# A change to a kernel

A Trainium2 kernel in raw Bass. Each change is traced through the code before it is run; then its result is given, and at the end why.

## The inputs

From the reference program:

~~~python
D_MODEL = 1024
BATCH = 1
SEQ = 256
DEPTH = 2
N_HEADS = 16
N_KV_HEADS = 4
HEAD_DIM = D_MODEL // N_HEADS
GROUP = N_HEADS // N_KV_HEADS
QKV_DIM = (N_HEADS + 2 * N_KV_HEADS) * HEAD_DIM
ROT_DIM = HEAD_DIM // 4
ROPE_THETA = 500000.0
MOBA_BLOCK = 256
MOBA_TOPK = 3
MOBA_QCHUNK = 16
SWA_WINDOW = 128
D_FF = 3584
N_EXPERTS = 8
TOP_K = 2
PLE_DIM = 256
LN_EPS = 1e-5
N_EVEN = (DEPTH + 1) // 2
N_ODD = DEPTH // 2
DN_HEADS = 4
DN_HEAD_DIM = 128
DN_WIDTH = DN_HEADS * DN_HEAD_DIM
DN_CONV = 4
DN_CHUNK = 64
SWA_HEADS = 8
SWA_HEAD_DIM = 64
SWA_WIDTH = SWA_HEADS * SWA_HEAD_DIM
DILATED_CONFIGS = ((128, 1), (512, 4), (2048, 16))
ATTN_BLOCK = 128
ROPE_DIM = SWA_HEAD_DIM // 4
D_MIX = DN_WIDTH + SWA_WIDTH
IN_SPLITS = (3 * DN_WIDTH, DN_WIDTH, DN_HEADS, DN_HEADS, SWA_WIDTH, SWA_WIDTH, SWA_WIDTH)
IN_WIDTH = sum(IN_SPLITS)
D_FF_2 = 2816
FFN_CONV = 3
NORM_EPS = 1e-6
_drawn_inputs = setup_inputs
def setup_inputs(seed=0):
    out = dict(first_inputs(seed))
    for name, value in second_inputs(seed + 1).items():
        if name != "x":
            out[name + "_2"] = value
    return out
def setup_inputs(seed=0):
    import zlib
    import numpy as np
    out = dict(_drawn_inputs(seed))
    spreads = {}
    factors = {'sinks': 5.671, 'post_ffn_norm_2': 3.32}
    for name, (base, spread) in spreads.items():
        noise = np.random.default_rng([zlib.crc32(name.encode()), seed]).standard_normal(out[name].shape)
        drawn = base * np.exp(spread * noise) if base else spread * noise
        out[name] = __import__('jax').numpy.asarray(drawn.astype(out[name].dtype))
    for name, factor in factors.items():
        out[name] = (out[name] * factor).astype(out[name].dtype)
    return out
~~~

## The kernel

This version passes the check below. Parts that the changes do not touch are left out, as marked.

~~~python
from contextlib import ExitStack
import numpy as np
import concourse.bass as bass
from concourse import mybir
F32R = mybir.dt.float32r
F32 = mybir.dt.float32
I32 = mybir.dt.int32
ALU = mybir.AluOpType
ACT = mybir.ActivationFunctionType
AXX = mybir.AxisListType.X
P = 128
S = 256
NT = S // P
DM = 1024
KC = DM // P
NHEAD = 16
DH = 64
# ... lines 18 to 22 left out
RAW = 6
# ... lines 24 to 40 left out
    def both(rule):
        return np.concatenate([rule(q0 - k0), rule(q1 - k1)], axis=1)
# ... lines 43 to 74 left out
    at, cols, n = {}, [], 0
    for name, a in parts.items():
        a = np.asarray(a, dtype=np.float32)
        at[name] = (n, a.shape[1])
# ... lines 79 to 87 left out
        self.turn, self.marked, self.seen = None, None, 0
# ... lines 89 to 94 left out
        self.events, self.turn = events, turn
    def __enter__(self):
        self.events.turn, self.events.marked = self.turn, {}
# ... lines 98 to 102 left out
        ev.turn = ev.marked = None
# ... lines 104 to 107 left out
        self.sem = events.ctx.enter_context(events.nc.semaphore(self.name)) if step else None
# ... lines 109 to 111 left out
    def mark(self, *key):
        self.n += self.step or 1
        if self.ev.marked is not None:
            self.ev.marked[self] = self.ev.marked.get(self, 0) + (self.step or 1)
            self.ev.plan.in_loop.add((self.name, key))
        self.ev.plan.value[self.name, key] = self.n
        return self.sem, self.step
    def at(self, *key):
        value = self.ev.plan.value
        v = value[self.name, key] if self.ev.plan.counted else value.get((self.name, key), 1)
        if self.counts:
            self.ev.seen = max(self.ev.seen, v + (self.ev.turn is None and (self.name, key) in self.ev.plan.in_loop)
                               * (NE - 1) * self.ev.plan.per.get(self.name, 0))
        if self.ev.turn is not None:
            return self.sem, v + self._turns()
        if (self.name, key) in self.ev.plan.in_loop:
            v += (NE - 1) * self.ev.plan.per.get(self.name, 0)
        return self.sem, v
# ... lines 130 to 143 left out
    def mark(self, *key):
        use = 1
        for before, n in self.ev.plan.opens.get(self.name, ()):
            if before < self.ev.seen:
                use = max(use, n)
        self.ev.plan.value[self.name, key] = use
        if self.ev.marked is not None:
            self.ev.plan.in_loop.add((self.name, key))
        return self.sem, 1
def build_program(nc, A, plan, debug=None):
    cst_np, cst_at = constants()
    NC = cst_np.shape[1]
    with ExitStack() as ctx:
        def sb(name, shape, dt=F32):
            return ctx.enter_context(nc.sbuf_tensor(name, shape, dt))
# ... lines 159 to 162 left out
        X = sb("X", [P, NT, DM])
        R = sb("R", [P, NT, DM])
        xT = [sb(f"xT_{part}", [P, KC, S], F32R) for part in ("hi", "lo")]
        aT = [sb(f"aT_{part}", [P, KC, S], F32R) for part in ("hi", "lo")]
# ... lines 167 to 169 left out
        msk = sb("msk", [P, 1024])
# ... lines 171 to 176 left out
        def carve(start, shapes):
# ... lines 178 to 185 left out
                out[name] = ap
                at += n
# ... lines 188 to 198 stand in the diff
        diag = R[:, 0, 0:NT * P].rearrange("p (t n) -> p t n", n=P)
        dn["vb"] = Rf[:, 0:1024].rearrange("p (a n) -> p a n", n=P)
        dn["kbg"] = Rf[:, 1024:1536].rearrange("p (a n) -> p a n", n=P)
        dn["kdec"] = Rf[:, 1536:2048].rearrange("p (a n) -> p a n", n=P)
# ... lines 203 to 218 left out
        bank = [ctx.enter_context(nc.psum_tensor(f"bank{b}", [P, 512], F32)) for b in range(8)]
# ... lines 220 to 222 left out
        ident, ones = C("ident"), C("ones")
        used = [0]
        def sm(*shape):
            n = int(np.prod(shape))
            ap = small[:, used[0]:used[0] + n]
            used[0] += n
            if len(shape) > 1:
                letters = "abcd"[:len(shape)]
                ap = ap.rearrange("p (" + " ".join(letters) + ") -> p " + " ".join(letters),
                                  **{c: s for c, s in zip(letters[1:], shape[1:])})
            return ap
        cos1, sin1 = sm(NT, 8), sm(NT, 8)
# ... lines 235 to 241 stand in the diff
        m1, m2, w1, w2 = sm(NT), sm(NT), sm(NT), sm(NT)
        memb, gates, posx = sm(NT, NE), sm(NT, NE), sm(NT, NE + 1)
        pcol, pcol2, gcol = sm(NT), sm(NT), sm(NT)
        flag_f = sm(1)
        tick = sm(9)
# ... lines 247 to 250 left out
        nsink = sm(NHEAD)
# ... lines 252 to 264 left out
            E.groups = Groups(ev, "groups", 1)
# ... lines 266 to 272 left out
        M = events("")
# ... lines 274 to 282 left out
        mask_in = ev.new("mask_loaded", 16)
# ... lines 284 to 287 left out
        probs, roped, maxed, exped = ev.new("probs"), ev.new("roped"), ev.new("maxed"), ev.new("exped")
# ... lines 289 to 293 left out
        def overflow_done():
            return V.free[3].at("ovf", "own", "sc", 1, 1)
        wo_halves = [("wo", t, nb, 2 * nb + t, (nb, t)) for nb in range(2) for t in range(NT)]
        y_halves = [("y", t, nb, 2 * t + nb, (t, nb)) for t in range(NT) for nb in range(2)]
# ... lines 298 to 304 stand in the diff
                    yield from [(("wo", L, i), "wu_out", (L - 2, i)) for i in range(4)]
                if L == 1:
                    yield (("experts",), None, None)
# ... lines 308 to 332 left out
        TURN = len(EXPERT)
        assert TURN % RAW == 0 and TURN % SPLIT == 0
        unit_at, n = {}, 0
        for key, arr, idx in stream_order():
# ... lines 337 to 344 left out
        after = expert_base + NE * TURN
# ... lines 346 to 359 left out
        def index(key, base=None):
            return unit_at[key] if base is None else base + order.index(key)
        order = [k for k, _, _ in EXPERT]
        def unit(E, pe, key, base=None):
# ... lines 364 to 372 left out
        def split_hi(E, ac, i):
            src = wait_loaded(E, ac, i)
# ... lines 375 to 384 left out
        def ahead(E, split, eng, key, base=None):
# ... lines 386 to 400 left out
        block = ctx.enter_context(nc.Block())
        @block.sync
        def _(sp):
            sp.dma_start(Rf, A["xT"].rearrange("p c n -> p (c n)")).then_inc(*first_x.mark())
            for key, arr, idx in stream_order():
                if key == ("experts",):
# ... lines 407 to 419 left out
                    with sp.Fori(0, NE) as e:
                        with ev.loop(e):
                            for j, (ekey, earr, eidx) in enumerate(EXPERT):
                                i = expert_base + j
                                sem, v = M.lo.at("unit", expert_base + (j - RAW) % TURN)
# ... lines 425 to 434 left out
                src = A[arr][idx] if len(idx) > 1 else A[arr][idx[0]]
# ... lines 436 to 440 left out
        def _(gp):
# ... lines 442 to 446 left out
            def load_vec(v):
                s = v % VSLOTS
                if v >= VSLOTS:
                    old = v - VSLOTS
                    if old >= 8:
                        gp.wait_ge(*x_ready.at(2, "mix" if old == 8 else "ffn", 1))
                    elif old % 2 == 0:
                        gp.wait_ge(*vec_used.at(old))
                    else:
                        gp.wait_ge(*x_ready.at(old // 4, "mix" if old % 4 == 1 else "ffn", 1))
                gp.dma_start(vec[:, s, :], A["vecs"][v]).then_inc(*vecs[s].mark())
            def load_mask(n):
                gp.dma_start(msk[:, :], A["masks"][n]).then_inc(*mask_in.mark())
            def load_layer(L):
                gp.wait_ge(*params.last())
# ... lines 462 to 464 left out
            gp.dma_start(cst[:, :], A["cst"]).then_inc(*consts.mark())
            load((pos_i[:, :], A["positions"], ("pos",)), (sinks, A["sinks"], ("sinks",)))
            load_mask(0)
            gp.wait_ge(*params.last())
            load((X[:, :, :], A["x"].rearrange("(t p) d -> p t d", p=P), ("X",)),
                 (alog, A["alog"], ("alog",)), (dtb, A["dtb"], ("dtb",)), (wr[:, :, :], A["wr"], ("wr",)))
# ... lines 471 to 477 stand in the diff
                gp.wait_ge(*params.last())
# ... lines 479 to 482 left out
            load_layer(2)
# ... lines 484 to 490 stand in the diff
                    load_mask(3)
                    gp.wait_ge(*x_ready.at(2, "ffn", 1))
                    load_layer(3)
            if debug:
                k = 0
                for L, w in debug["dump"]:
                    gp.wait_ge(*x_ready.at(L, w, 1))
                    gp.dma_start(A["dbg"][k].rearrange("(t p) d -> p t d", p=P), X[:, :, :]).then_inc(*stored.mark("dbg", k))
                    k += 1
        @block.tensor
        def _(pe):
            def open_bank(E, b):
                before, n = E.free[b].opened(E.groups)
                if before:
                    pe.wait_ge(E.free[b].sem, n)
                return bank[b]
            def transposes(stage, ready, scaled=False):
                for t in range(NT):
                    pe.wait_ge(*ready(t))
                    for g in range(2):
                        o = open_bank(M, 2 * t + g)
                        for c in range(4):
                            dst, src = o[:, c * P:(c + 1) * P], X[:, t, (4 * g + c) * P:(4 * g + c + 1) * P]
# ... lines 514 to 528 left out
            def part(name, L, units, n, lhs, b0, i, t):
                key = (units, L, 2 * n + i)
                u = unit(M, pe, key)
                o = open_bank(M, b0 + t) if i == 0 else bank[b0 + t]
                for kc in range(4 * i, 4 * i + 4):
                    mm = mm3(o[:, :], [a[:, kc, t * P:(t + 1) * P] for a in lhs],
                             [w[:, (kc % 4) * 512:(kc % 4 + 1) * 512] for w in u], kc == 0, kc == KC - 1)
                last = (name, L, n, t) if i else ("unit",) + key
                if i or t:
                    mm.then_inc(*M.groups.mark(*last))
                if t:
                    released(M, unit_at[key], *last)
            def linear(name, L, blocks, lhs, units=None):
                for n in range(blocks):
                    for i in range(2):
                        for t in range(NT):
                            part(name, L, units or name, n, lhs, (2 * n) % 4, i, t)
            def features(o, key_a, key_b, cols, name_a, names_b):
                for i, key in enumerate((key_a, key_b)):
                    u = unit(M, pe, key)
                    for half in range(2):
                        for m in range(2):
                            for kc in range(4 * i, 4 * i + 4):
                                c0 = (kc % 4) * 512 + cols(half, m)
                                mm = mm3(o[half][:, m * S:(m + 1) * S], [w[:, c0:c0 + P] for w in u],
                                         [a[:, kc, :] for a in xT], kc == 0 and m == 0, kc == KC - 1, lone=False)
                        if i == 1:
                            mm.then_inc(*M.groups.mark(*names_b[half]))
                    if i == 0:
                        mm.then_inc(*M.groups.mark(*name_a))
# ... lines 559 to 612 stand in the diff
                        if stage[0] < 2:
                            pe.wait_ge(*M.free[2 * t + g].at("xT", stage, t, g))
# ... lines 615 to 652 left out
                nc.tensor.matmul(o[:, 0:NE], C("before"), memb[:, 0, :], start=True, stop=True)
                nc.tensor.matmul(o[:, NE:2 * NE], ones, memb[:, 0, :], start=True, stop=False)
                nc.tensor.matmul(o[:, NE:2 * NE], C("before"), memb[:, 1, :], start=False, stop=True)
# ... lines 656 to 698 left out
                def turn(f):
                    pe.wait_ge(*E.free[5 + 2 * (f % 2)].at(tag, "h", f))
                    o = open_bank(E, 2 + f % 2)
                    for c in range(4):
                        mm = nc.tensor.transpose(o[:, c * P:(c + 1) * P], moe["h"][:, f % 2, c * P:(c + 1) * P], ident)
                    mm.then_inc(*E.groups.mark(tag, "tr", f))
# ... lines 705 to 738 left out
            def delta(L):
# ... lines 740 to 864 left out
                for t in range(NT):
# ... lines 866 to 869 left out
                    mm.then_inc(*M.groups.mark("oT", L, t))
            for L in range(2):
# ... lines 872 to 875 left out
                else:
# ... lines 877 to 888 stand in the diff
                if L == 0:
# ... lines 890 to 912 left out
                for nb in range(2):
                    for t in range(NT):
                        o = open_bank(M, 4 + 2 * nb + t)
                        for kc in range(2):
                            mm = nc.tensor.matmul(o[:, :], pT[:, kc, t * P:(t + 1) * P],
                                                  u[:, kc * DM + nb * 512:kc * DM + (nb + 1) * 512],
                                                  start=(kc == 0), stop=(kc == 1))
                        mm.then_inc(*M.groups.mark("pp", L, nb, t))
                released(M, unit_at["pp", L], "pp", L, 1, 1)
            for L in range(2, 4):
                keep_warm(WARM_PLE if L == 2 else WARM_RMS, 0 if L == 2 else 6)
# ... lines 924 to 936 stand in the diff
                dense_ffn(L)
        @block.scalar
        def _(ac):
            def wait_self(E=M):
                ac.wait_ge(*E.act.last())
            def walk(*key):
                ahead(M, split_hi, ac, key)
            def copy_T(stage, L):
                for t in range(NT):
                    for g in range(2):
                        if L < 2:
                            ac.wait_ge(*M.groups.at("tx", stage, t, g))
                            src = bank[2 * t + g][:, :].rearrange("p (c n) -> p c n", n=P)
                        else:
                            ac.wait_ge(*M.free[2 * t + g].at("xT", stage, t, g))
                            src = turned_in[:, 2 * t + g, :, :]
                        nc.scalar.copy(xT[0][:, 4 * g:4 * g + 4, t * P:(t + 1) * P], src) \
                            .then_inc(*M.act.mark("xT", stage, t, g))
            def block_out(name, L, n, b0, dst, scale=1.0):
                for t in range(NT):
# ... lines 957 to 1003 stand in the diff
            def sum_squares(L, which, src, ready):
                if M.act.n:
                    wait_self()
                for t in range(NT):
                    ac.wait_ge(*ready(t))
# ... lines 1009 to 1013 left out
            def half_squares(L, which, halves):
                wait_self()
                for name, t, nb, b, key in halves:
                    ac.wait_ge(*M.groups.at(name, L, *key))
                    nc.scalar.activation(junk[:, t, nb * 512:(nb + 1) * 512], bank[b][:, :], ACT.Square,
                                         accum_out=ss[:, t, nb:nb + 1]).then_inc(*M.act.mark("sq", L, which, nb, t))
                root(L, which, ss[:, :, 0], 1.0 / DM, C("rms_eps"))
            def dense_act(L):
                n = FFN_STEPS[L]
                for s in range(n):
# ... lines 1024 to 1037 left out
                    for half, buf in enumerate((ffn["cbg"], ffn["cbv"])):
                        ac.wait_ge(*M.groups.at("gu", L, s, half))
                        for m in range(2):
                            c = half * 22 + 2 * s + m
                            ins = nc.scalar.activation(buf[:, s % 2, m, :], bank[b + half][:, m * S:(m + 1) * S], ACT.Identity,
                                                       bias=fcw[:, c, 3:4], scale=fcw[:, c, 2:3])
# ... lines 1044 to 1060 left out
            def experts(E, tag, base):
                def walk(*key):
                    ahead(E, split_hi, ac, key, base)
# ... lines 1064 to 1077 left out
                def turned(f):
                    ac.wait_ge(*E.groups.at(tag, "tr", f))
                    if f >= 2:
                        ac.wait_ge(*E.groups.at(tag, "dn", f - 2))
                    nc.scalar.copy(hTe[0][:, f % 2, :], bank[2 + f % 2][:, :]).then_inc(*E.act.mark(tag, "hTe", f))
# ... lines 1083 to 1100 left out
            def delta(L):
# ... lines 1102 to 1158 left out
                for t in range(NT):
                    ac.wait_ge(*M.free[t].at("grow", L, t))
                    for h in range(DN_H):
                        ins = nc.scalar.activation(dn["gam"][:, t * DN_H + h, :], dn["gam"][:, t * DN_H + h, :], ACT.Exp,
                                                   bias=ngc[:, t, h:h + 1])
# ... lines 1164 to 1188 left out
                nc.scalar.activation(rn8, ss, ACT.Sqrt, bias=C("rms_eps"), scale=1.0 / P).then_inc(*M.act.mark("ort", L))
                block_out("in", L, 6, 2, att["qn"][:, :, 1024:1536])
                for t in range(NT):
                    ac.wait_ge(*M.groups.at("oT", L, t))
                    nc.scalar.copy(aT[0][:, 0:4, t * P:(t + 1) * P], bank[t][:, :].rearrange("p (c n) -> p c n", n=P)) \
                        .then_inc(*M.act.mark("oT", L, t))
            M.ev.seen = V.ev.seen = 0
            ac.wait_ge(*first_x.at())
            nc.scalar.copy(xT[0][:, :, :], Rf.rearrange("p (c n) -> p c n", n=S)).then_inc(*M.act.mark("xT", "first"))
# ... lines 1198 to 1201 left out
            nc.scalar.activation(sin1, red, ACT.Sin).then_inc(*angles_done.mark("sin"))
            ac.wait_ge(*angles.at("cos"))
            nc.scalar.activation(cos1, ang, ACT.Sin).then_inc(*angles_done.mark("cos"))
            ac.wait_ge(*params.at("sinks"))
# ... lines 1206 to 1214 stand in the diff
                copy_T((L, "mix"), L)
                if L == 0:
                    dense_act(0)
                else:
                    ac.wait_ge(*params.at("wr"))
                    nc.scalar.copy(wr_s[0][:, :, :], wr[:, :, :]).then_inc(*M.act.mark("wr"))
                    ac.wait_ge(*decided.at("m"))
                    nc.scalar.activation(w2, w2, ACT.Exp).then_inc(*M.act.mark("w2"))
# ... lines 1223 to 1237 left out
                for nb in range(2):
                    walk("pg", L, 2 * nb)
                    for t in range(NT):
                        b = (2 * nb + t) % 4
                        ac.wait_ge(*M.groups.at("pg", L, nb, t))
                        nc.scalar.activation(att["sg"][:, 2 * nb + t, :], bank[b][:, :], ACT.Sigmoid).then_inc(*M.free[b].mark("pg", L, nb, t))
                    walk("pg", L, 2 * nb + 1)
            for L in range(2, 4):
                sum_squares(L, "in", X, lambda t: x_ready.at(*((1, "ple", t) if L == 2 else (2, "ffn", t))))
                copy_T((L, "in"), L)
# ... lines 1248 to 1255 stand in the diff
                walk("wo", L, 3)
                sum_squares(L, "pre", X, lambda t: x_ready.at(L, "mix", t))
# ... lines 1258 to 1262 left out
        def _(ve):
# ... lines 1264 to 1268 left out
            def chain(ins, E=M, *key):
                step(ins, E, *key)
                sync(E)
            def walk(*key):
                ahead(M, split_lo, ve, key)
            def rest_T(stage, L):
                for t in range(NT):
                    for g in range(2):
                        ve.wait_ge(*M.groups.at("tx", stage, t, g))
                        ve.wait_ge(*M.act.at("xT", stage, t, g))
                        cols = slice(t * P, (t + 1) * P)
                        hi = xT[0][:, 4 * g:4 * g + 4, cols].bitcast(F32)
                        dst = xT[1][:, 4 * g:4 * g + 4, cols]
                        if L < 2:
                            V_.tensor_tensor(dst, bank[2 * t + g][:, :].rearrange("p (c n) -> p c n", n=P), hi, ALU.subtract) \
                                .then_inc(*M.free[2 * t + g].mark("xT", stage, t, g))
# ... lines 1285 to 1287 left out
            def vec_row(v):
                s = v % VSLOTS
                ve.wait_ge(vecs[s].sem, 16 * (v // VSLOTS + 1))
                return vec[:, s, :]
            def rope(L, blocks, h0, h1, cos, sin):
                n_h = h1 - h0
                for t in range(NT):
                    for name, n, b in blocks:
                        ve.wait_ge(*M.free[b + t].at(name, L, n, t))
                    q = (att["qn"] if L < 2 else qk2)[:, t, h0 * DH:h1 * DH].rearrange("p (h d) -> p h d", d=DH)
                    x1, x2 = q[:, :, 0:8], q[:, :, 8:16]
                    c = cos[:, t, :].unsqueeze(1).to_broadcast([P, n_h, 8])
                    s = sin[:, t, :].unsqueeze(1).to_broadcast([P, n_h, 8])
                    tm = [att["tmp"][:, i, 0:n_h, :] for i in range(4)]
                    step(V_.tensor_tensor(tm[0], x1, c, ALU.mult))
                    step(V_.tensor_tensor(tm[1], x2, s, ALU.mult))
                    step(V_.tensor_tensor(tm[2], x2, c, ALU.mult))
# ... lines 1305 to 1353 stand in the diff
                        take(t, nb)
                        step(V_.bn_stats(st6[:, t, nb, :], R[:, t, nb * 512:(nb + 1) * 512]))
# ... lines 1356 to 1510 left out
                        V_.tensor_tensor(r, r, bank[2 * t + nb][:, :], ALU.add).then_inc(*E.free[2 * t + nb].mark(tag, which, "sc", t, nb))
# ... lines 1512 to 1515 left out
                def walk(*key):
                    ahead(E, split_lo, ve, key, base)
# ... lines 1518 to 1749 left out
            chain(V_.tensor_tensor(ang, ang, rnd, ALU.subtract))
            V_.tensor_scalar(ang, ang, PI, -PI, ALU.min, ALU.max).then_inc(*angles.mark("cos"))
            ve.wait_ge(*params.at("sinks"))
            chain(V_.tensor_scalar(nsink, sinks, -1.0, None, ALU.mult))
            ve.wait_ge(*angles_done.at("cos"))
# ... lines 1755 to 1766 stand in the diff
                                            bank[b][:, :], ALU.mult, ALU.add).then_inc(*M.free[b].mark(name, L, nb, t))
                    ve.wait_ge(*M.free[b].at(name, L, nb, t))
                def take_wo(t, nb):
                    if t == 0:
                        walk("wo", L, 2 * nb)
# ... lines 1772 to 1781 left out
                if L == 1:
                    ve.wait_ge(*M.act.at("wr"))
                    V_.tensor_tensor(wr_s[1][:, :, :], wr[:, :, :], wr_s[0][:, :, :].bitcast(F32), ALU.subtract).then_inc(*wsmall.mark("wr"))
# ... lines 1785 to 1826 left out
            for L in range(2, 4):
                pre_norm(L, "in", "in")
                if L == 3:
# ... lines 1830 to 1836 stand in the diff
                pre_norm(L, "mix", "pre")
                walk("wo", L, 3)
# ... lines 1839 to 1841 left out
def layout(a):
# ... lines 1843 to 1850 left out
    def paired(g, u):
        lead, n = g.shape[:-2], g.shape[-1] // 256
        k = len(lead)
        both = np.stack([w.reshape(lead + (2, 4, P, n, 256)) for w in (g, u)], axis=-2)
        both = both.transpose(tuple(range(k)) + (k + 3, k, k + 2, k + 1, k + 4, k + 5))
# ... lines 1856 to 1876 left out
    for L in range(2):
        rowsv += [np32("ln_mix_g")[L], np32("ln_mix_b")[L], np32("ln_ffn_g")[L], np32("ln_ffn_b")[L]]
    for L in range(2):
# ... lines 1880 to 1887 left out
    for name, src in (("wu_eg", "w_exp_gate"), ("wu_eu", "w_exp_up")):
# ... lines 1889 to 1924 left out
~~~

## The check

Each version is built for the chip and then run in the instruction-level simulator with its race detector on. The run must end, and the outputs must be finite and agree with the reference within bounds. A version can fail by a data race, a semaphore race, a deadlock, NaN or inf, wrong values, a read of memory that it has not written, or a refusal by the build. The simulator fills memory that was never written with NaN and refuses most reads of bytes that still belong to an earlier tile.

## Change 1, to the kernel above

~~~diff
--- before.py
+++ after.py
@@ -188,11 +188,10 @@
             assert at <= ARENA, at
             return out
         att = carve(0, [("qn", (NT, 1536)), ("kd", (NT, 4, 2, DH)), ("qT", (8, S)), ("kT", (4, S)),
-                        ("pt", (2, 384)), ("tmp", (4, 20, 8))])
+                        ("pt", (2, 384)), ("tmp", (4, 20, 8)), ("pr", (2, 2, 384))])
         qk2 = vec
-        for name, t in (("s", 0), ("pr", 1)):
-            att[name] = att["qn"][:, t, 0:768].rearrange("p (i n) -> p i n", i=2)
         Rf = R[:, :, :].rearrange("p t d -> p (t d)")
+        att["s"] = Rf[:, 0:1536].rearrange("p (i e n) -> p i e n", i=2, e=2)
         att["sg"] = Rf.rearrange("p (a n) -> p a n", n=512)
         dn = carve(0, [("cv", (12, S)), ("z", (NT, 512)), ("gB", (N_DN, P)), ("bB", (N_DN, P)),
                        ("gam", (N_DN, P)), ("kb", (DN_H, S)), ("DT", (N_DN, P)), ("Xl", (N_DN, P))])
@@ -235,7 +234,7 @@
         ang, red, rnd = sm(NT, 8), sm(NT, 8), sm(NT, 8)
         pos_f = sm(NT)
         sinks = sm(NHEAD)
-        nmax, rsum, esink, rden = sm(2, 2), sm(2, 2), sm(2, 2), sm(2, 2)
+        nmax, rsum, esink, rden = sm(2, 2, 2), sm(2, 2, 2), sm(2, 2, 2), sm(2, 2, 2)
         st6, mv, sd, rstd = sm(NT, 2, 6), sm(NT, 2), sm(NT), sm(NT)
         ss = sm(NT, DN_H)
         lg, lg2, oh1, oh2, sc8 = sm(NT, NE), sm(NT, NE), sm(NT, NE), sm(NT, NE), sm(NT, NE)
@@ -298,7 +297,7 @@
         def stream_order():
             for L in range(4):
                 if L < 2:
-                    yield from [(("qkv", L, i), "wu_qkv", (L, i)) for i in range(6)]
+                    yield from [(("qkv", L, i), "wu_qkv", (L, i)) for i in (4, 5, 0, 1, 2, 3)]
                     yield from [(("wo", L, i), "wu_o", (L, i)) for i in range(4)]
                 else:
                     yield from [(("in", L, i), "wu_in", (L - 2, i)) for i in range(14)]
@@ -471,7 +470,7 @@
             load_vec(0)
             load_vec(1)
             for L in range(2):
-                gp.wait_ge(*maxed.at(L, NHEAD - 1))
+                gp.wait_ge(*M.free[1].at("sc", L, 15))
                 load_mask(1 if L == 0 else 3)
                 load_vec(4 * L + 2)
                 load_vec(4 * L + 3)
@@ -484,7 +483,7 @@
             for L in (2, 3):
                 gp.wait_ge(*inverse.at(L, LEVELS - 1, "LT", 1))
                 load_mask(2)
-                gp.wait_ge(*maxed.at(L, 7))
+                gp.wait_ge(*M.free[1].at("sc", L, 7))
                 load_vec(2 * L + 4)
                 load_vec(2 * L + 5)
                 if L == 2:
@@ -559,54 +558,108 @@
                         released(M, unit_at[key], *name_a)
                     else:
                         released(M, unit_at[key], *names_b[1])
-            def attention(L, heads, kchunk, out0):
-                def scores(h):
-                    j, lo = h // 2, DH * (h % 2)
-                    o = open_bank(M, 4 + h % 2)
-                    q = att["qT"][lo:lo + DH, j, :]
-                    k = att["kT"][lo:lo + DH, kchunk(h), :]
-                    nc.tensor.matmul(o[:, 0:P], q[:, 0:P], k[:, 0:P], start=True, stop=True)
-                    nc.tensor.matmul(o[:, P:3 * P], q[:, P:S], k[:, :], start=True, stop=True) \
-                        .then_inc(*M.groups.mark("sc", L, h))
-                def turn(h):
-                    pe.wait_ge(*probs.at(L, h))
-                    o = open_bank(M, 6 + h % 2)
+            def scores(L, p, kc):
+                b = 4 * (1 - p % 2)
+                o = [open_bank(M, b + e) for e in range(2)]
+                for t in range(NT):
+                    for e in range(2):
+                        q = att["qT"][DH * e:DH * (e + 1), p, t * P:(t + 1) * P]
+                        k = att["kT"][DH * e:DH * (e + 1), kc, 0:(t + 1) * P]
+                        mm = nc.tensor.matmul(o[e][:, t * P:(2 * t + 1) * P], q, k, start=True, stop=True)
+                        if t == 1:
+                            mm.then_inc(*M.groups.mark("sc", L, 2 * p + e))
+            def turn_probs(L, p):
+                pe.wait_ge(*probs.at(L, p))
+                for e in range(2):
+                    o = open_bank(M, 6 + e)
                     for c in range(3):
-                        mm = nc.tensor.transpose(o[:, c * P:(c + 1) * P], att["pr"][:, h % 2, c * P:(c + 1) * P], ident)
-                    mm.then_inc(*M.groups.mark("pt", L, h))
-                def values(h):
-                    j, lo = h // 2, DH * (h % 2)
-                    o = bank[2 + j % 2] if h % 2 else open_bank(M, 2 + j % 2)
-                    pe.wait_ge(*M.free[6 + h % 2].at("pt", L, h))
-                    vcol = 1280 + DH * (h // 4) if L < 2 else 1024 + DH * h
-                    nc.tensor.matmul(o[lo:lo + DH, 0:S], att["qn"][:, 0, vcol:vcol + DH], att["pt"][:, h % 2, 0:S],
+                        mm = nc.tensor.transpose(o[:, c * P:(c + 1) * P], att["pr"][:, p % 2, e, c * P:(c + 1) * P], ident)
+                    mm.then_inc(*M.groups.mark("pt", L, 2 * p + e))
+            def values(L, p):
+                o = open_bank(M, 2 + p % 2)
+                vcol = [1280 + DH * (p // 2)] * 2 if L < 2 else [1024 + DH * (2 * p + e) for e in range(2)]
+                for e in range(2):
+                    pe.wait_ge(*M.free[6 + e].at("pt", L, 2 * p + e))
+                    nc.tensor.matmul(o[DH * e:DH * (e + 1), 0:S], att["qn"][:, 0, vcol[e]:vcol[e] + DH], att["pt"][:, e, 0:S],
                                      start=True, stop=False)
-                    nc.tensor.matmul(o[lo:lo + DH, P:S], att["qn"][:, 1, vcol:vcol + DH], att["pt"][:, h % 2, S:S + P],
-                                     start=False, stop=True).then_inc(*M.groups.mark("pv", L, h))
-                for i in range(heads + 3):
-                    if i < heads:
-                        scores(i)
-                    if 2 <= i < heads + 2:
-                        turn(i - 2)
+                    mm = nc.tensor.matmul(o[DH * e:DH * (e + 1), P:S], att["qn"][:, 1, vcol[e]:vcol[e] + DH], att["pt"][:, e, S:S + P],
+                                          start=False, stop=True)
+                mm.then_inc(*M.groups.mark("pv", L, p))
+            def turn_heads(L, key, srcs, ready, banks):
+                for t in range(NT):
+                    pe.wait_ge(*ready(t))
+                    o = open_bank(M, banks + t)
+                    for c in range(4):
+                        mm = nc.tensor.transpose(o[:, c * P:(c + 1) * P], srcs(t, c), ident)
+                    mm.then_inc(*M.groups.mark("qkT", L, t, key))
+            def turned_heads(L, key, banks):
+                for t in range(NT):
+                    pe.wait_ge(*M.free[banks + t].at("qkT", L, t, key))
+            def out_ready(L, pairs):
+                for p in pairs:
+                    pe.wait_ge(*M.free[2 + p % 2].at("pv", L, p))
+            def mixer(L):
+                def keys(t, c):
+                    return att["kd"][:, t, c, :, :].rearrange("p a b -> p (a b)")
+                def queries(g):
+                    return lambda t, c: att["qn"][:, t, (4 * g + c) * P:(4 * g + c + 1) * P]
+                def block(n, b0, halves=(0, 1)):
+                    for i in halves:
+                        for t in range(NT):
+                            part("qkv", L, "qkv", n, xT, b0, i, t)
+                block(2, 2)
+                block(0, 0)
+                turn_heads(L, "k", keys, lambda t: roped.at(L, t, NHEAD), 6)
+                block(1, 2, (0,))
+                turn_heads(L, 0, queries(0), lambda t: roped.at(L, t, 0), 6)
+                turned_heads(L, "k", 6)
+                turned_heads(L, 0, 6)
+                scores(L, 0, 0)
+                scores(L, 1, 0)
+                block(1, 2, (1,))
+                for i in range(2, 11):
+                    if i == 4:
+                        turn_heads(L, 1, queries(1), lambda t: roped.at(L, t, 8), 6)
+                        turned_heads(L, 1, 6)
+                    if i < 8:
+                        scores(L, i, i // 2)
+                    if i < 10:
+                        turn_probs(L, i - 2)
                     if i >= 3:
-                        values(i - 3)
-            def turn_qk(L, nq):
-                for t in range(NT):
-                    pe.wait_ge(*roped.at(L, t, NHEAD if L < 2 else 0))
-                    for g in range(nq // 4 + 1):
-                        o = open_bank(M, (3 * t + g) % 4)
-                        for c in range(4):
-                            if L >= 2:
-                                src = qk2[:, t, (4 * g + c) * P:(4 * g + c + 1) * P]
-                            elif g < nq // 4:
-                                src = att["qn"][:, t, (4 * g + c) * P:(4 * g + c + 1) * P]
-                            else:
-                                src = att["kd"][:, t, c, :, :].rearrange("p a b -> p (a b)")
-                            mm = nc.tensor.transpose(o[:, c * P:(c + 1) * P], src, ident)
-                        mm.then_inc(*M.groups.mark("qkT", L, t, g))
-                for t in range(NT):
-                    for g in range(nq // 4 + 1):
-                        pe.wait_ge(*M.free[(3 * t + g) % 4].at("qkT", L, t, g))
+                        values(L, i - 3)
+                    if i >= 8 and i < 10:
+                        if i == 8:
+                            out_ready(L, range(4))
+                        part("wo", L, "wo", 0, aT, 0, 0, i - 8)
+                out_ready(L, range(4, 8))
+                out_projection(L)
+            def out_projection(L):
+                for t in range(NT):
+                    part("wo", L, "wo", 0, aT, 0, 1, t)
+                for i in range(2):
+                    for t in range(NT):
+                        part("wo", L, "wo", 1, aT, 2, i, t)
+            def local_attention(L):
+                def both(t, c):
+                    return qk2[:, t, c * P:(c + 1) * P]
+                turn_heads(L, 0, both, lambda t: roped.at(L, t, 0), 0)
+                turn_heads(L, "k", lambda t, c: both(t, 4 + c), lambda t: roped.at(L, t, 0), 2)
+                turned_heads(L, 0, 0)
+                turned_heads(L, "k", 2)
+                for i in range(7):
+                    if i < 4:
+                        scores(L, i, i)
+                    if 2 <= i < 6:
+                        turn_probs(L, i - 2)
+                    if i >= 3:
+                        values(L, i - 3)
+                    if i >= 4 and i < 6:
+                        if i == 4:
+                            for t in range(NT):
+                                pe.wait_ge(*M.free[t].at("oT", L, t))
+                        part("wo", L, "wo", 0, aT, 0, 0, i - 4)
+                out_ready(L, range(4))
+                out_projection(L)
             def xT_ready(stage):
                 for t in range(NT):
                     for g in range(2):
@@ -877,12 +930,7 @@
                     keep_warm(WARM_PLE, 0)
                     transposes((L, "in"), lambda t: x_ready.at(0, "ple", t))
                     xT_ready((L, "in"))
-                linear("qkv", L, 3, xT)
-                turn_qk(L, 8)
-                attention(L, NHEAD, lambda h: h // 4, 0)
-                for j in range(8):
-                    pe.wait_ge(*M.free[2 + j % 2].at("pv", L, j))
-                linear("wo", L, 2, aT)
+                mixer(L)
                 keep_warm(WARM_LN, 6)
                 transposes((L, "mix"), lambda t: x_ready.at(L, "mix", t))
                 xT_ready((L, "mix"))
@@ -924,13 +972,7 @@
                 transposes((L, "in"), lambda t: prenorm.at(L, "in", t), True)
                 xT_ready((L, "in"))
                 delta(L)
-                turn_qk(L, 4)
-                attention(L, 8, lambda h: h // 2, 4)
-                for t in range(NT):
-                    pe.wait_ge(*M.free[t].at("oT", L, t))
-                for j in range(4):
-                    pe.wait_ge(*M.free[2 + j % 2].at("pv", L, j))
-                linear("wo", L, 2, aT)
+                local_attention(L)
                 keep_warm(WARM_RMS, 6)
                 transposes((L, "mix"), lambda t: prenorm.at(L, "mix", t), True)
                 xT_ready((L, "mix"))
@@ -957,47 +999,71 @@
                     ac.wait_ge(*M.groups.at(name, L, n, t))
                     nc.scalar.activation(dst[:, t, :], bank[b0 + t][:, :], ACT.Copy, scale=scale) \
                         .then_inc(*M.free[b0 + t].mark(name, L, n, t))
-            def qkv_out(L):
-                for n in range(3):
-                    walk("qkv", L, 2 * n)
-                    block_out("qkv", L, n, (2 * n) % 4, att["qn"][:, :, n * 512:(n + 1) * 512], DH ** -0.5 if n < 2 else 1.0)
-                    walk("qkv", L, 2 * n + 1)
-            def copy_qkT(L, nq):
-                for t in range(NT):
-                    for g in range(nq // 4 + 1):
-                        b = (3 * t + g) % 4
-                        ac.wait_ge(*M.groups.at("qkT", L, t, g))
-                        dst = att["qT"][:, 4 * g:4 * g + 4, t * P:(t + 1) * P] if g < nq // 4 \
-                            else att["kT"][:, :, t * P:(t + 1) * P]
-                        nc.scalar.copy(dst, bank[b][:, :].rearrange("p (c n) -> p c n", n=P)) \
-                            .then_inc(*M.free[b].mark("qkT", L, t, g))
-            def attention(L, heads, out0):
-                def exps(h):
-                    i = h % 2
-                    ac.wait_ge(*maxed.at(L, h))
-                    if h >= 2:
-                        ac.wait_ge(*M.groups.at("pt", L, h - 2))
+            def copy_heads(L, key, banks, dst):
+                for t in range(NT):
+                    ac.wait_ge(*M.groups.at("qkT", L, t, key))
+                    nc.scalar.copy(dst[:, :, t * P:(t + 1) * P], bank[banks + t][:, :].rearrange("p (c n) -> p c n", n=P)) \
+                        .then_inc(*M.free[banks + t].mark("qkT", L, t, key))
+            def exps(L, p):
+                i = p % 2
+                for e in range(2):
+                    ac.wait_ge(*M.free[4 * (1 - i) + e].at("sc", L, 2 * p + e))
+                if L == 1:
+                    ac.wait_ge(*maxed.at(p))
+                if p >= 2:
+                    ac.wait_ge(*M.groups.at("pt", L, 2 * (p - 2) + 1))
+                for e in range(2):
                     for q, (a, b) in enumerate(((0, P), (P, 3 * P))):
-                        ins = nc.scalar.activation(att["pr"][:, i, a:b], att["s"][:, i, a:b], ACT.Exp,
-                                                   bias=nmax[:, i, q:q + 1], accum_out=rsum[:, i, q:q + 1])
-                    if L == 1:
-                        ins = nc.scalar.activation(esink[:, i, :], nmax[:, i, :], ACT.Exp, bias=sinks[:, h:h + 1])
-                    ins.then_inc(*exped.mark(L, h))
-                def turned(h):
-                    ac.wait_ge(*M.groups.at("pt", L, h))
-                    if h >= 2:
-                        ac.wait_ge(*M.groups.at("pv", L, h - 2))
-                    nc.scalar.copy(att["pt"][:, h % 2, :], bank[6 + h % 2][:, 0:384]).then_inc(*M.free[6 + h % 2].mark("pt", L, h))
-                def out(j):
-                    ac.wait_ge(*M.groups.at("pv", L, 2 * j + 1))
-                    nc.scalar.copy(aT[0][:, out0 + j, :], bank[2 + j % 2][:, 0:S]).then_inc(*M.act.mark("aT", L, j))
-                for i in range(heads + 3):
-                    if i < heads:
-                        exps(i)
-                    if 2 <= i < heads + 2:
-                        turned(i - 2)
-                    if i >= 4 and i % 2 == 0:
-                        out(i // 2 - 2)
+                        ins = nc.scalar.activation(att["pr"][:, i, e, a:b], att["s"][:, i, e, a:b], ACT.Exp,
+                                                   bias=nmax[:, i, e, q:q + 1], scale=-1.0, accum_out=rsum[:, i, e, q:q + 1])
+                if L == 1:
+                    ins = nc.scalar.activation(esink[:, i, :, :], esink[:, i, :, :], ACT.Exp)
+                ins.then_inc(*exped.mark(L, p))
+            def turned(L, p):
+                for e in range(2):
+                    ac.wait_ge(*M.groups.at("pt", L, 2 * p + e))
+                    if p and e == 0:
+                        ac.wait_ge(*M.groups.at("pv", L, p - 1))
+                    nc.scalar.copy(att["pt"][:, e, :], bank[6 + e][:, 0:384]).then_inc(*M.free[6 + e].mark("pt", L, 2 * p + e))
+            def heads_out(L, p, out0):
+                ac.wait_ge(*M.groups.at("pv", L, p))
+                nc.scalar.copy(aT[0][:, out0 + p, :], bank[2 + p % 2][:, 0:S]).then_inc(*M.act.mark("aT", L, p))
+            def mixer(L):
+                def block(n, b0):
+                    block_out("qkv", L, n, b0, att["qn"][:, :, n * 512:(n + 1) * 512], DH ** -0.5 if n < 2 else 1.0)
+                walk("qkv", L, 4)
+                block(2, 2)
+                walk("qkv", L, 5)
+                walk("qkv", L, 0)
+                block(0, 0)
+                walk("qkv", L, 1)
+                copy_heads(L, "k", 6, att["kT"])
+                walk("qkv", L, 2)
+                copy_heads(L, 0, 6, att["qT"][:, 0:4, :])
+                exps(L, 0)
+                exps(L, 1)
+                block(1, 2)
+                for i in range(2, 12):
+                    if i == 4:
+                        copy_heads(L, 1, 6, att["qT"][:, 4:8, :])
+                    if i < 8:
+                        exps(L, i)
+                    if i == 2:
+                        walk("qkv", L, 3)
+                    if i < 10:
+                        turned(L, i - 2)
+                    if i >= 4:
+                        heads_out(L, i - 4, 0)
+            def local_attention(L):
+                copy_heads(L, 0, 0, att["qT"][:, 0:4, :])
+                copy_heads(L, "k", 2, att["kT"])
+                for i in range(8):
+                    if i < 4:
+                        exps(L, i)
+                    if 2 <= i < 6:
+                        turned(L, i - 2)
+                    if i >= 4:
+                        heads_out(L, i - 4, 4)
             def root(L, which, src, scale, eps):
                 ac.wait_ge(*stats.at(L, which))
                 nc.scalar.activation(sd, src, ACT.Sqrt, bias=eps, scale=scale).then_inc(*rooted.mark(L, which))
@@ -1206,9 +1272,7 @@
             for L in range(2):
                 if L:
                     copy_T((L, "in"), L)
-                qkv_out(L)
-                copy_qkT(L, 8)
-                attention(L, NHEAD, 0)
+                mixer(L)
                 for i in range(4):
                     walk("wo", L, i)
                 root(L, "mix", mv[:, :, 1], 1.0, C("ln_eps"))
@@ -1248,8 +1312,7 @@
                 delta(L)
                 walk("in", L, 12)
                 walk("in", L, 13)
-                copy_qkT(L, 4)
-                attention(L, 8, 4)
+                local_attention(L)
                 for i in range(3):
                     walk("wo", L, i)
                 half_squares(L, "mix", wo_halves)
@@ -1305,49 +1368,76 @@
                     chain(V_.tensor_tensor(tm[3], x1, s, ALU.mult))
                     step(V_.tensor_tensor(x1, tm[0], tm[1], ALU.subtract))
                     last = V_.tensor_tensor(x2, tm[2], tm[3], ALU.add)
-                    if L < 2 and h0:
+                    if h0 == NHEAD:
                         chain(last)
                         k = att["qn"][:, t, 1024:1280].rearrange("p (h d) -> p h d", d=DH)
                         V_.tensor_copy(att["kd"][:, t, :, 0, :], k)
                         last = V_.tensor_copy(att["kd"][:, t, :, 1, :], k)
                     last.then_inc(*roped.mark(L, t, h0))
                     ve.wait_ge(*roped.at(L, t, h0))
-            def attention(L, heads, out0):
-                ve.wait_ge(mask_in.sem, 16 * (L + 1 if L < 2 else 2 * L))
-                def scores(h):
-                    i, b = h % 2, 4 + h % 2
-                    ve.wait_ge(*M.groups.at("sc", L, h))
-                    if h >= 2:
-                        ve.wait_ge(*exped.at(L, h - 2))
-                    V_.tensor_tensor(att["s"][:, i, :], bank[b][:, 0:384], msk[:, 0:384], ALU.add).then_inc(*M.free[b].mark("sc", L, h))
-                    ve.wait_ge(*M.free[b].at("sc", L, h))
+            def scores(L, p):
+                i, b = p % 2, 4 * (1 - p % 2)
+                if p == 0:
+                    ve.wait_ge(mask_in.sem, 16 * (L + 1 if L < 2 else 2 * L))
+                if p >= 2:
+                    ve.wait_ge(*exped.at(L, p - 2))
+                for e in range(2):
+                    ve.wait_ge(*M.groups.at("sc", L, 2 * p + e))
                     for q, (a, c) in enumerate(((0, P), (P, 3 * P))):
-                        ins = V_.tensor_reduce(nmax[:, i, q:q + 1], att["s"][:, i, a:c], AXX, ALU.max, negate=True)
-                    if L == 1:
-                        chain(ins)
-                        ins = V_.tensor_scalar(nmax[:, i, :], nmax[:, i, :], nsink[:, h:h + 1], None, ALU.min)
-                    ins.then_inc(*maxed.mark(L, h))
-                def normalise(h):
-                    i = h % 2
-                    ve.wait_ge(*exped.at(L, h))
-                    if L == 1:
-                        chain(V_.tensor_tensor(rsum[:, i, :], rsum[:, i, :], esink[:, i, :], ALU.add))
-                    chain(V_.reciprocal(rden[:, i, :], rsum[:, i, :]))
-                    for q, (a, c) in enumerate(((0, P), (P, 3 * P))):
-                        ins = V_.tensor_scalar(att["pr"][:, i, a:c], att["pr"][:, i, a:c], rden[:, i, q:q + 1], None, ALU.mult)
-                    ins.then_inc(*probs.mark(L, h))
-                def rest(j):
-                    ve.wait_ge(*M.groups.at("pv", L, 2 * j + 1))
-                    ve.wait_ge(*M.act.at("aT", L, j))
-                    V_.tensor_tensor(aT[1][:, out0 + j, :], bank[2 + j % 2][:, 0:S], aT[0][:, out0 + j, :].bitcast(F32), ALU.subtract) \
-                        .then_inc(*M.free[2 + j % 2].mark("pv", L, j))
-                for i in range(heads + 3):
-                    if i < heads:
-                        scores(i)
-                    if 1 <= i <= heads:
-                        normalise(i - 1)
-                    if i >= 4 and i % 2 == 0:
-                        rest(i // 2 - 2)
+                        ins = V_.tensor_tensor_reduce(att["s"][:, i, e, a:c], bank[b + e][:, a:c], msk[:, a:c], -1.0, 3.0e38,
+                                                      ALU.add, ALU.min, accum_out=nmax[:, i, e, q:q + 1])
+                    ins.then_inc(*M.free[b + e].mark("sc", L, 2 * p + e))
+                if L == 1:
+                    two = [P, 2, 2]
+                    for e in range(2):
+                        ve.wait_ge(*M.free[b + e].at("sc", L, 2 * p + e))
+                    chain(V_.tensor_tensor(nmax[:, i, :, :], nmax[:, i, :, :], nsink[:, 2 * p:2 * p + 2].unsqueeze(2).to_broadcast(two), ALU.min))
+                    ins = V_.tensor_tensor(esink[:, i, :, :], nmax[:, i, :, :], sinks[:, 2 * p:2 * p + 2].unsqueeze(2).to_broadcast(two), ALU.add)
+                    ins.then_inc(*maxed.mark(p))
+            def normalise(L, p):
+                i = p % 2
+                ve.wait_ge(*exped.at(L, p))
+                if L == 1:
+                    chain(V_.tensor_tensor(rsum[:, i, :, :], rsum[:, i, :, :], esink[:, i, :, :], ALU.add))
+                chain(V_.reciprocal(rden[:, i, :, :], rsum[:, i, :, :]))
+                for q, (a, c) in enumerate(((0, P), (P, 3 * P))):
+                    pr = att["pr"][:, i, :, a:c]
+                    ins = V_.tensor_tensor(pr, pr, rden[:, i, :, q:q + 1].to_broadcast([P, 2, c - a]), ALU.mult)
+                ins.then_inc(*probs.mark(L, p))
+            def heads_rest(L, p, out0):
+                ve.wait_ge(*M.groups.at("pv", L, p))
+                ve.wait_ge(*M.act.at("aT", L, p))
+                V_.tensor_tensor(aT[1][:, out0 + p, :], bank[2 + p % 2][:, 0:S], aT[0][:, out0 + p, :].bitcast(F32), ALU.subtract) \
+                    .then_inc(*M.free[2 + p % 2].mark("pv", L, p))
+            def mixer(L):
+                walk("qkv", L, 4)
+                rope(L, (("qkv", 2, 2),), NHEAD, NHEAD + 4, cos1, sin1)
+                walk("qkv", L, 5)
+                walk("qkv", L, 0)
+                rope(L, (("qkv", 0, 0),), 0, 8, cos1, sin1)
+                walk("qkv", L, 1)
+                scores(L, 0)
+                scores(L, 1)
+                walk("qkv", L, 2)
+                normalise(L, 0)
+                rope(L, (("qkv", 1, 2),), 8, 16, cos1, sin1)
+                for i in range(2, 12):
+                    if i < 8:
+                        scores(L, i)
+                    if i == 2:
+                        walk("qkv", L, 3)
+                    if i < 9:
+                        normalise(L, i - 1)
+                    if i >= 4:
+                        heads_rest(L, i - 4, 0)
+            def local_attention(L):
+                for i in range(8):
+                    if i < 4:
+                        scores(L, i)
+                    if 1 <= i < 5:
+                        normalise(L, i - 1)
+                    if i >= 4:
+                        heads_rest(L, i - 4, 4)
             def layer_norm(L, which, v, take):
                 for nb in range(2):
                     for t in range(NT):
@@ -1755,12 +1845,7 @@
             for L in range(2):
                 if L:
                     rest_T((L, "in"), L)
-                for i in range(5):
-                    walk("qkv", L, i)
-                rope(L, (("qkv", 0, 0), ("qkv", 1, 2)), 0, NHEAD, cos1, sin1)
-                walk("qkv", L, 5)
-                rope(L, (("qkv", 2, 0),), NHEAD, NHEAD + 4, cos1, sin1)
-                attention(L, NHEAD, 0)
+                mixer(L)
                 def take(t, nb, name, b):
                     ve.wait_ge(*M.groups.at(name, L, *((nb, t) if name == "wo" else (t, nb))))
                     V_.scalar_tensor_tensor(R[:, t, nb * 512:(nb + 1) * 512], X[:, t, nb * 512:(nb + 1) * 512], ALPHA,
@@ -1830,7 +1915,7 @@
                     walk("dn", 2, FFN_STEPS[2] - 1)
                 delta(L)
                 walk("in", L, 13)
-                attention(L, 8, 4)
+                local_attention(L)
                 for i in range(3):
                     walk("wo", L, i)
                 post_norm(L, "mix", 4 + 2 * L, wo_halves)
~~~

### Trace

1. The hunks in order.
- `att` gains `pr` (2,2,384); `att["s"]` moves from `qn` to `Rf[:, 0:1536]`.
- `nmax, rsum, esink, rden` become (2,2,2).
- The qkv stream order becomes 4,5,0,1,2,3.
- The gpsimd waits move from `maxed` to `M.free[1]` "sc".
- PE: heads go in pairs. Scores use banks 4,5 (p even) or 0,1 (p odd), turned probs use 6,7, values use 2,3; the projections are interleaved.
- The layer bodies call `mixer` and `local_attention`.
- ACT: there is a new `copy_heads`; `exps`, `turned` and `heads_out` go per pair.
- DVE: `tensor_tensor_reduce` replaces add and max; there are new `scores`, `normalise` and `heads_rest`; rope is split in three.

2. Space. `att` was 3072+1024+2048+1024+768+640 = 8576 floats, and `pr` adds 1536, giving 10112. The printed `dn` carve holds 3072+1024 for `cv` and `z`, and six further arrays. With `dn["gam"]` indexed `t * DN_H + h` (8 rows of 128), each is 1024 floats, so 10240 in all already fits under the same assert. The arena does not grow. `small` gains 16 floats; its size is in a left-out line, so that closes only as a small growth.

3. Does the moved `s` overwrite live data? `Rf[:, 0:1536]` aliases `vb` and `kbg`, which `delta` uses, and the initial xT. DVE writes `s` only after `M.groups.at("sc", L, 2 * p + e)`. PE issues those matmuls after all of `delta`, and the Trainium skill's TensorE page states that MATMULs complete in program order. The ACT copy of the first xT precedes the matmuls that feed "sc". After the mixer, `take` writes R on DVE, after `normalise` has waited on the last `exped`. Closed.

4. Does `pr` at 8576..10112 hit `DT` and `Xl`? ACT writes it in `exps(L, 0)` after `free[4]` and `free[5]` "sc", which DVE raises behind its own `delta` and behind PE's. In L<2 the same wait stands before the first write. `normalise` reads `pr` after `exped`; `turn_probs` reads it after `probs`; the rewrite for p waits on "pt" of `2 * (p - 2) + 1`, the last transpose of pair p-2. Closed.

5. Arithmetic. `tensor_tensor_reduce` with ADD, scale -1 and MIN from 3.0e38 gives s = -(score+mask) and nmax = -max. `exps` takes scale -1.0 and bias nmax, so exp(score+mask-max). In L=1, nmax becomes min(nmax, -sink) and esink = nmax+sink, exponentiated in place after `maxed.at(p)`. The slice along e picks heads 2p and 2p+1, and the broadcast is over q. One input is in PSUM and one in SBUF, which the PSUM page allows. Argument order and where the scale acts rest on the builder's definition, not printed.

6. Score shapes. t=0 writes columns 0:128 with keys 0:128; t=1 writes 128:384 with keys 0:256. These match `(0,P),(P,3P)`. e=0 (partitions 0..63) goes to bank b and e=1 (64..127) to b+1, so two row tiles never share a bank. In `values`, e selects output partitions 0:64 or 64:128 of one bank; `start=True` for e=1 clears only has_written bits, on quadrants 2 and 3, and no data by the PSUM page, so e=0 data stays.

7. Bank turnover, L=0. Block 2 opens 2,3; block 0 opens 0,1; "k" takes 6,7; block 1's first half reopens 2,3 after ACT's `block(2, 2)`. Queries 0 reuse 6,7 after the "k" copy. Scores(0) takes 4,5; scores(1) takes 0,1 after `block(0, 0)`. The second half of block 1 then adds in 2,3, untouched meanwhile. Values(0) at i=3 opens bank 2 after ACT's `block(1, 2)`. Wo block 0 opens bank 0 at i=8 after DVE has freed head 14 there.

8. Can the start deadlock? DVE ropes keys, then queries 0..7, then waits for scores 0 and 1, then `walk("qkv", L, 2)`. PE's scores precede the half that needs unit 3. If a walk readies the next unit, walk 2 suffices; if it waits for its own unit's release, unit 2 was released before the scores. The old ACT code, walking 2n and then waiting for block n, which uses unit 2n+1, shows at least one unit of lead. ACT does exps 0 and 1 before `block(1, 2)`, while DVE's rope 8..16 waits for that block afterward: no cycle.

9. Middle trip i=4. PE turns queries 1 through 6,7 after ACT's `turned(1)` at i=3, which needs pv(0), issued at PE's i=3. ACT copies first at i=4, then `exps(4)`; DVE's `scores(4)` needs only `exped(2)` and sc 8,9. `turned(2)` needs pv(1), which PE issues after `turn_probs(2)`. `heads_rest(0)` frees bank 2 before values(2) at i=5. Consistent.

10. Last trips. At i=8 PE waits for pairs 0..3; ACT and DVE finish pair 3 at i=7, which needs sc 14,15 and pt of pair 5, all issued by PE's i=7. Wo unit 0 follows qkv 3 in the stream, and `walk("qkv", L, 3)` is at i=2 on both engines. ACT ends with `heads_out(7)` at i=11 and DVE with `heads_rest(7)`. `out_ready` 4..7 precedes kc 4..7. Closed.

11. Are the `free` values right? The printed `mark` infers the use from `ev.seen`. Each new mark follows a `groups.at` by its own engine on that bank: sc and pv on DVE, pt and qkT on ACT. At DVE's i=5, seen is sc 11, marked before values(2) opens bank 2, so `heads_rest(1)` is not taken for a later use.

12. L≥2. `turn_heads` uses 0,1 and 2,3, behind "oT" and "in" 6 through `open_bank`. Wo half 0 reads kc 0..3, which are oT, and waits `free[t]` "oT". Rope's `h0 == NHEAD` stays false for h0=0. DVE's i=4 `heads_rest(0)` precedes values(2). Head 7 is p=3, e=1, bank 1, matching gpsimd's wait; head 15 likewise. The mask and vec reloads right behind these waits come after the last score read.

13. Small buffers. `nmax` and `esink` for p are rewritten after `exped(p-2)`; `rsum` is rewritten by ACT after sc of p, which DVE raises after `normalise(p-2)`. Ordered.

14. Weighing. No printed line gives a fault. The riskiest new access is `s` over R, closed by DVE's wait on "sc" behind PE's in-order matmuls. What stays open is the size of `small`, the exact reach of `ahead` and the meaning of the fused reduce. The forecast is a pass.

Verdict before the run: it passes the check (chance of passing: 80 in 100).

### Result

The version passed the check. It also gave the right result on a Trainium2 chip.

## Why change 1 passed

A near version deadlocked:

~~~text
DeadlockException: Deadlock detected!
simulate(): machine quiescent with 17 timeline(s) still parked — deadlock:
  core 0 I-1101: parked on SemWait { wait: SyncWait { sync_type: semaphore, id: 101, ant_name: Some("free0"), wait_mode: sem_ge_imm, wait_value: Some(2), wait_reg: None }, receive_overhead_ns: 12 }
  core 0 I-11094: parked on SemWait { wait: SyncWait { sync_type: semaphore, id: 101, ant_name: Some("free0"), wait_mode: sem_ge_imm, wait_value: Some(3), wait_reg: None }, receive_overhead_ns: 4 }
[cut]
~~~

From that version to this one:

~~~diff
--- before.py
+++ after.py
@@ -608,8 +608,8 @@
                         for t in range(NT):
                             part("qkv", L, "qkv", n, xT, b0, i, t)
-                block(2, 0)
-                block(0, 2)
+                block(2, 2)
+                block(0, 0)
                 turn_heads(L, "k", keys, lambda t: roped.at(L, t, NHEAD), 6)
-                block(1, 0, (0,))
+                block(1, 2, (0,))
                 turn_heads(L, 0, queries(0), lambda t: roped.at(L, t, 0), 6)
                 turned_heads(L, "k", 6)
@@ -617,5 +617,5 @@
                 scores(L, 0, 0)
                 scores(L, 1, 0)
-                block(1, 0, (1,))
+                block(1, 2, (1,))
                 for i in range(2, 11):
                     if i == 4:
@@ -1033,8 +1033,8 @@
                     block_out("qkv", L, n, b0, att["qn"][:, :, n * 512:(n + 1) * 512], DH ** -0.5 if n < 2 else 1.0)
                 walk("qkv", L, 4)
-                block(2, 0)
+                block(2, 2)
                 walk("qkv", L, 5)
                 walk("qkv", L, 0)
-                block(0, 2)
+                block(0, 0)
                 walk("qkv", L, 1)
                 copy_heads(L, "k", 6, att["kT"])
@@ -1043,5 +1043,5 @@
                 exps(L, 0)
                 exps(L, 1)
-                block(1, 0)
+                block(1, 2)
                 for i in range(2, 12):
                     if i == 4:
@@ -1412,8 +1412,8 @@
             def mixer(L):
                 walk("qkv", L, 4)
-                rope(L, (("qkv", 2, 0),), NHEAD, NHEAD + 4, cos1, sin1)
+                rope(L, (("qkv", 2, 2),), NHEAD, NHEAD + 4, cos1, sin1)
                 walk("qkv", L, 5)
                 walk("qkv", L, 0)
-                rope(L, (("qkv", 0, 2),), 0, 8, cos1, sin1)
+                rope(L, (("qkv", 0, 0),), 0, 8, cos1, sin1)
                 walk("qkv", L, 1)
                 scores(L, 0)
@@ -1421,5 +1421,5 @@
                 walk("qkv", L, 2)
                 normalise(L, 0)
-                rope(L, (("qkv", 1, 0),), 8, 16, cos1, sin1)
+                rope(L, (("qkv", 1, 2),), 8, 16, cos1, sin1)
                 for i in range(2, 12):
                     if i < 8:
~~~

The place most easily broken is the point where PE leaves block 1 half accumulated. `block(1, 2, (0,))` opens banks 2 and 3, and only `block(1, 2, (1,))` completes them. Between the two, `scores(L, 1, 0)` opens banks 0 and 1, since `b = 4 * (1 - p % 2)` is 0 for p = 1. In the passing version those banks last held block 0, which ACT has already released through `block(0, 0)`, so PE goes on to the second half.

The near version put block 1 in banks 0 and 1. There `scores(L, 1, 0)` calls `open_bank` on bank 0, which waits for block 1's release. ACT can give that release only after the second half, which PE issues after the scores. PE thus waits for work behind it on its own queue.

The counts on "free0" fit: block 2's release is 1, block 1's is 2, scores(1)'s is 3. The park at `wait_value: Some(2)` is likely PE opening bank 0, and the one at 3 likely ACT's `exps(L, 1)`, which also stands before ACT's `block(1, 0)`. The message names neither engine.

The rule comes from the code: a bank whose group is still open must not be opened again ahead of the instruction that finishes the group.

The trace in hindsight. The forecast was right. Step 7 decided it: "The second half of block 1 then adds in 2,3, untouched meanwhile", with scores(1) in 0,1 after `block(0, 0)`. The last step instead called `s` over R the riskiest access.

Step 11 is false where it guards `heads_rest(1)` by "marked before values(2) opens bank 2": `2 + p % 2` gives bank 3 for p = 1, next opened by values(3) at i = 6. The conclusion survives.

Step 8 rested on a guess about the left-out body of `ahead`, step 5 on the unprinted definition of `tensor_tensor_reduce`, and step 2 on the unprinted size of `small`. The pass settles all three for the simulator, and the right chip result settles them for the chip.

To carry over. When a change splits an accumulation group and issues other work between its halves, list the banks that work opens and check that none is the bank still held, and that no release which that work waits for comes after that work or after the second half.
